# A change to a kernel

A Trainium2 kernel in raw Bass. Each change is traced through the code before it is run; then its result is given, and at the end why.

## The inputs

From the reference program:

~~~python
D_MODEL = 1024
BATCH = 1
SEQ = 1024
DEPTH = 1
MIX_WIDTH = D_MODEL
GLA_HEADS = 4
GLA_WIDTH = MIX_WIDTH // 2
GLA_DV = GLA_WIDTH // GLA_HEADS
GLA_DK = GLA_DV // 2
GLA_RANK = 16
GLA_TAU = 16.0
HG_HEADS = 4
HG_WIDTH = MIX_WIDTH - GLA_WIDTH
HG_DK = HG_WIDTH // HG_HEADS
HG_DV = HG_DK
CHUNK = 64
IN_SIZES = (GLA_HEADS * GLA_DK, GLA_HEADS * GLA_DK, GLA_WIDTH, GLA_WIDTH, GLA_RANK,
            HG_WIDTH, HG_WIDTH, HG_WIDTH, HG_WIDTH)
IN_COLS = GLA_HEADS * GLA_DK * 2 + GLA_WIDTH * 2 + GLA_RANK + HG_WIDTH * 4
N_GROUPS = 4
EXPERTS_PER_GROUP = 8
N_EXPERTS = N_GROUPS * EXPERTS_PER_GROUP
EXPERT_FF = D_MODEL // 4
TOP_K = 2
EPS = 1e-6
kernel_name = "hymba_gla_hgrn2_hmoe_adaln"
_drawn_inputs = setup_inputs
def setup_inputs(seed: int = 0) -> dict:
    key = jax.random.key(seed)
    ks = jax.random.split(key, 24)
    f32 = jnp.float32
    def nrm(k, shape, fan_in, mult=1.0):
        return jax.random.normal(k, shape, f32) * (mult * fan_in ** -0.5)
    L, D = DEPTH, D_MODEL
    return {
        "x": jax.random.normal(ks[0], (BATCH, SEQ, D), f32),
        "c": jax.random.normal(ks[1], (BATCH, D), f32),
        "w_ada": nrm(ks[2], (L, D, 6 * D), D, 0.5),
        "b_ada": 0.02 * jax.random.normal(ks[3], (L, 6 * D), f32),
        "norm1_g": 1.0 + 0.02 * jax.random.normal(ks[4], (L, D), f32),
        "w_in": nrm(ks[5], (L, D, IN_COLS), D),
        "gla_w_a2": nrm(ks[6], (L, GLA_RANK, GLA_HEADS * GLA_DK), GLA_RANK),
        "gla_b_a": 0.1 * jax.random.normal(ks[7], (L, GLA_HEADS * GLA_DK), f32),
        "gla_norm_g": 1.0 + 0.02 * jax.random.normal(ks[8], (L, GLA_DV), f32),
        "hg_norm_g": 1.0 + 0.02 * jax.random.normal(ks[9], (L, HG_DV), f32),
        "hg_lb_logits": 0.1 * jax.random.normal(ks[10], (L + 1, HG_WIDTH), f32),
        "w_out": nrm(ks[11], (L, MIX_WIDTH, D), MIX_WIDTH),
        "norm2_g": 1.0 + 0.02 * jax.random.normal(ks[12], (L, D), f32),
        "w_rg": nrm(ks[13], (L, D, N_GROUPS), D),
        "b_rg": 0.01 * jax.random.normal(ks[14], (L, N_GROUPS), f32),
        "w_re": nrm(ks[15], (L, D, N_EXPERTS), D),
        "b_re": 0.01 * jax.random.normal(ks[16], (L, N_EXPERTS), f32),
        "w_exp_gate": nrm(ks[17], (L, N_EXPERTS, D, EXPERT_FF), D),
        "w_exp_up": nrm(ks[18], (L, N_EXPERTS, D, EXPERT_FF), D),
        "w_exp_down": nrm(ks[19], (L, N_EXPERTS, EXPERT_FF, D), EXPERT_FF),
        "w_ada_final": nrm(ks[20], (D, 2 * D), D, 0.5),
        "b_ada_final": 0.02 * jax.random.normal(ks[21], (2 * D,), f32),
        "norm_f_g": 1.0 + 0.02 * jax.random.normal(ks[22], (D,), f32),
    }
def setup_inputs(seed=0):
    import zlib
    import numpy as np
    out = dict(_drawn_inputs(seed))
    spreads = {}
    factors = {'norm1_g': 5.477,
     'gla_b_a': 5.729,
     'gla_norm_g': 8.0,
     'hg_norm_g': 8.0,
     'hg_lb_logits': 4.004,
     'norm2_g': 5.421,
     'b_rg': 8.0,
     'b_re': 8.0,
     'norm_f_g': 8.839,
     'b_ada_final': 2.698}
    for name, (base, spread) in spreads.items():
        noise = np.random.default_rng([zlib.crc32(name.encode()), seed]).standard_normal(out[name].shape)
        drawn = base * np.exp(spread * noise) if base else spread * noise
        out[name] = __import__('jax').numpy.asarray(drawn.astype(out[name].dtype))
    for name, factor in factors.items():
        out[name] = (out[name] * factor).astype(out[name].dtype)
    return out
~~~

## The kernel

This version passes the check below. Parts that the changes do not touch are left out, as marked.

~~~python
from contextlib import ExitStack
import concourse.bass as bass
from concourse import mybir
F32 = mybir.dt.float32
F32R = mybir.dt.float32r
BF16 = mybir.dt.bfloat16
I32 = mybir.dt.int32
U32 = mybir.dt.uint32
U8 = mybir.dt.uint8
ALU = mybir.AluOpType
ACT = mybir.ActivationFunctionType
AX = mybir.AxisListType.X
P = 128
EPS = 1e-6
C = 96
BIG = 1e30
GMIN = -40.0
LEVELS = [64, 32, 16, 8, 4]
NL = len(LEVELS)
KB = 1024
BASE = 16512
def layer_kernel(nc, x, c, w_ada, b_ada, norm1_g, w_in, gla_w_a2, gla_b_a, gla_norm_g, hg_norm_g,
                 hg_lb_logits, w_out, norm2_g, w_rg, b_rg, w_re, b_re, w_exp_gate, w_exp_up,
                 w_exp_down, w_ada_final, b_ada_final, norm_f_g, out):
    T, D = x.shape[1], x.shape[2]
    NT = T // P
    KD = D // P
    HALF = 512
    NE, FF = w_exp_gate.shape[1], w_exp_gate.shape[3]
    NG = w_rg.shape[2]
    EG = NE // NG
    FB = FF // P
# ... lines 33 to 38 left out
    KS, KC = 6, 2
    NCH = KS // KC
    assert T & (T - 1) == 0
    GLA_UNITS, HG_UNITS = 2, 4
    UNITS = GLA_UNITS + HG_UNITS
# ... lines 44 to 87 left out
        if is_gla(u):
            return ["v0", "v1"] if i < NT // 2 else ["g0", "g1"]
        return ["g0", "v0"]
    ADA = {"sh1": (0, 0), "sc1": (0, D), "gt1": (0, 2 * D), "sh2": (0, 3 * D), "sc2": (0, 4 * D),
           "gt2": (0, 5 * D), "shf": (1, 0), "scf": (1, D)}
# ... lines 93 to 101 stand in the diff
        return UNIT_ADA[u + 1] if u + 1 < UNITS else None
    def row_jobs(v):
        return [("row", v, 0), ("row", v, 1)] if v else []
    SLOTS = 5
    OVERFLOW_STEPS = (26, 28)
# ... lines 107 to 143 left out
    ITEMS = NL + 3
    with ExitStack() as ctx:
# ... lines 146 to 191 left out
        XL = at("XL", 136, [P, NL, T])
# ... lines 193 to 206 left out
        MASK = at("MASK", 200.5, [P, NL + 1, P], U8)
        GT2B = at("GT2B", 201.25, [P, D])
# ... lines 209 to 246 left out
        XGTH = at("XGTH", 120, [P, 2, KS, C], F32R)
        XGTL = at("XGTL", 124.5, [P, 2, KS, C], F32R)
# ... lines 249 to 251 left out
        GU_AT, DN_AT = [64, 0, 16, 48, 136], [80, 32, 40, 88, 152]
# ... lines 253 to 255 left out
        WDN = [at(f"WDN{s}", o, [P, FB, D]) for s, o in enumerate(DN_AT)]
        XG = at("XG", 104, [P, 2, D])
        ATTH = at("ATTH", 130.5, [P, FB, C], F32R)
        ATTL = at("ATTL", 131.25, [P, FB, C], F32R)
        SIL = at("SIL", 132, [C, FF])
        ATT = at("ATT", 133, [C, FF])
        SILX = at("SILX", 132, [P, FB, C])
        ATTX = at("ATTX", 133, [P, FB, C])
        WDL = [at(f"WDL{s}", o, [P, FB, D], F32R) for s, o in enumerate(DN_AT)]
        WDH = [at("WDH0", 184, [P, FB, D], F32R), at("WDH1", 176, [P, FB, D], F32R)]
# ... lines 266 to 317 left out
        PS = ctx.enter_context(nc.psum_tensor("PS", [P, 8 * HALF], F32))
# ... lines 319 to 332 left out
        GU = [PS[:, (2 + i) * HALF:(3 + i) * HALF] for i in range(2)]
        YP = [PS[:, (4 + 2 * i) * HALF:(6 + 2 * i) * HALF] for i in range(2)]
# ... lines 335 to 345 left out
        gain_d = nc.dram_tensor("ada_gains", [6, D], F32, kind="Internal").ap()
# ... lines 347 to 357 left out
        gt2_in = sem("gt2_in")
# ... lines 359 to 415 left out
        nx_ready = sem("nx_ready")
# ... lines 417 to 421 left out
        wexp_in = [sem(f"wexp_in{s}") for s in range(SLOTS)]
        wdn_in = [sem(f"wdn_in{s}") for s in range(SLOTS)]
# ... lines 424 to 426 left out
        atth_ready = sem("atth_ready")
        xg_in = [sem(f"xg_in{s}") for s in range(2)]
# ... lines 429 to 437 left out
        att_ready = sem("att_ready")
        y_ready = sem("y_ready")
        y_ev = sem("y_ev")
# ... lines 441 to 468 left out
        def _(sp):
            def load_x(g):
                sp.dma_start(XR[:, 2 * g:2 * g + 2, :], x_rows[:, 2 * g:2 * g + 2, :]).then_inc(x_in[g], 16)
            def load_early(v):
                for k in range(KD):
# ... lines 474 to 476 left out
                    elif n >= 8:
                        sp.wait_ge(ast_used, SCALE_SLICES.index(k) + 1)
                    sp.dma_start(AST[:, n % 8, :], ada_slice(v, k)).then_inc(slab_in[n % 8], 16)
            def load_chunk(n):
                slot, col = chunk_slot[n], chunk_col[n]
                sp.dma_start(WF[:, slot, :, :], win[:, :, col:col + P]).then_inc(w_raw[slot], 16)
# ... lines 483 to 511 left out
            sp.wait_ge(e_mul, ITEMS * UNITS)
# ... lines 513 to 525 left out
            def load_gate_up(e, s, done):
                sp.dma_start(WGU[s][:, 0], expert_of(w_exp_gate, e).rearrange("a (p k) f -> p (a k) f", k=KD)).then_inc(done, 16)
                sp.dma_start(WGU[s][:, 1], expert_of(w_exp_up, e).rearrange("a (p k) f -> p (a k) f", k=KD)).then_inc(done, 16)
            def load_down(e, s, done):
                sp.dma_start(WDN[s][:, :, :], expert_of(w_exp_down, e).rearrange("a (j p) n -> p (a j) n", p=P)).then_inc(done, 16)
            def load_expert(e, s, done, done_down):
                load_gate_up(e, s, done)
                load_down(e, s, done_down)
            sp.wait_ge(wo_ready, NT)
            load_expert(1, 1, wexp_in[1], wdn_in[1])
            load_down(2, 2, wdn_in[2])
            for t in range(NT - 1):
                if t == 4:
                    sp.wait_ge(wo_ready, NT + 4)
                    load_gate_up(0, 0, wexp_in[0])
                if t == 6:
                    sp.wait_ge(wo_ready, NT + 6)
                    load_down(0, 0, wdn_in[0])
                sp.wait_ge(xn_ready, t + 1)
                sp.dma_start(xn_d[t * P:(t + 1) * P, :], XN[:, t % 2, :]).then_inc(xn_st[t % 2], 16)
                if t < LENT:
                    sp.dma_start(x1_d[t], X1[:, t, :]).then_inc(x1_st, 16)
            sp.wait_ge(wo_ready, 2 * NT)
            load_gate_up(2, 2, wexp_in[2])
            load_expert(3, 3, wexp_in[3], wdn_in[3])
# ... lines 551 to 557 stand in the diff
            for n in range(SLOTS, NE):
                sp.wait_ge(gu_ready, n - SLOTS + 1)
                load_gate_up(n, n % SLOTS, wexp_in[n % SLOTS])
                if SLOTS < n <= DOWN_LATE:
                    load_down_next(n - 1)
                if n >= DOWN_LATE:
                    load_down_next(n)
            sp.wait_ge(gu_ready, NE - 2)
            sp.wait_ge(y_ready, NE - 2)
            for t in range(LENT):
                sp.dma_start(X1[:, t, :], x1_d[t]).then_inc(x_in[t // 2], 16)
            sp.wait_ge(y_ready, NE)
            sp.wait_ge(nx_ready, 1)
            nx = sp.value_load(NXI[:, :], min_val=0, max_val=NX)
            with sp.If(nx > 0):
                sp.sem_inc(x_go, 1)
                with sp.Fori(0, NX) as i:
                    with sp.If(nx > i):
                        sp.wait_ge(x_go, i + 1)
                        e = sp.value_load(XE[:, bass.ds(i, 1)], min_val=0, max_val=NE - 1)
                        load_expert(e, 1, xw_in, xw_in)
# ... lines 579 to 593 left out
        def _(pool):
# ... lines 595 to 624 left out
            def store_gain(i, row, g):
                pool.wait_ge(gain_ready, i + 1)
                pool.dma_start(gain_d[row:row + 1, :].rearrange("a (p k) -> p (a k)", k=KD), g[:]).then_inc(gain_st, 16)
# ... lines 628 to 632 left out
            pool.dma_start(GT1B[:], gain_d[0:1, :].to_broadcast([P, D])).then_inc(gt1_in, 16)
# ... lines 634 to 637 left out
            pool.dma_start(XN[:, 0, :], gain_d[4:5, :].to_broadcast([P, D])).then_inc(gt1_in, 16)
            pool.dma_start(XN[:, 1, :], gain_d[5:6, :].to_broadcast([P, D])).then_inc(gt1_in, 16)
            pool.wait_ge(ot_st[2], 16 * 4)
            pool.dma_start(BR[:, 0:NG], b_rg.to_broadcast([P, NG])).then_inc(later_in, 16)
            pool.dma_start(BR[:, NG:], b_re.to_broadcast([P, NE])).then_inc(later_in, 16)
# ... lines 643 to 658 left out
            def gather(n):
                if n >= 2:
                    pool.wait_ge(t_ready, n - 1)
                pool.indirect_dma_start(
                    out=XG[0:C, n % 2, :], out_offset=None, in_=xn_d,
                    in_offset=bass.IndirectOffsetOnAxis(ap=IDXG[:, n:n + 1], axis=0),
                    bounds_check=T - 1, oob_is_err=False).then_inc(xg_in[n % 2], 16)
            def scatter(n):
                pool.wait_ge(y_ev, n + 1)
# ... lines 668 to 679 left out
            pool.wait_ge(nx_ready, 1)
            nx = pool.value_load(NXI[:, :], min_val=0, max_val=NX)
            with pool.If(nx > 0):
# ... lines 683 to 689 left out
                with nc.allow_non_contiguous_dma(reason="one index a slot"):
# ... lines 691 to 715 left out
        def _(act):
# ... lines 717 to 737 left out
            for t in range(4):
                A(XR[:, t, :], XR[:, t, :], ACT.Copy, scale=RR[:, t:t + 1]).then_inc(xr_ready, 1)
            act.wait_ge(table_zero, 16)
            def high(u, name):
                n = chunk_at[(u, name)]
                slot = chunk_slot[n]
                act.wait_ge(w_raw[slot], 16 * chunk_slot[0:n + 1].count(slot))
                A(WH[:, slot], WF[:, slot], ACT.Copy).then_inc(wh_ready, 1)
# ... lines 746 to 760 left out
            def item(u, i):
                if i == NL + 1:
                    act.wait_ge(b_ready, 2 * u + 2)
                else:
                    act.wait_ge(e_sub, (ITEMS - 1) * u + min(i, NL + 1) + 1)
# ... lines 766 to 775 left out
            def k_evac(u, name, half):
# ... lines 777 to 779 left out
                if u >= 2 and name in "qk":
                    act.wait_ge(e_mul, ITEMS * (u - 1))
                if name == "q":
                    dk = P // heads(u)
                    A(Q[:, u % 2, hs], src, ACT.Copy, scale=float(dk) ** -0.5).then_inc(f, 1)
                elif name == "k":
                    A(K[:, u % 2, hs], src, ACT.Copy).then_inc(f, 1)
                elif name == "ga":
                    A(GA[:, hs], src[0:2 * RANK, :], ACT.Copy).then_inc(f, 1)
# ... lines 789 to 800 left out
            def log_gate(u):
# ... lines 802 to 804 left out
                else:
# ... lines 806 to 809 left out
                    act.wait_ge(e_mul, ITEMS * (u - 1))
# ... lines 811 to 814 left out
            def gv_evac(u, i):
# ... lines 816 to 818 left out
                tiles, part = slice(2 * (i % 4), 2 * (i % 4) + 2), i // 4
                dst = GVB[:, tiles, 2 * P * part:2 * P * (part + 1)] if is_gla(u) else GVH[:, tiles, :]
                A(dst, src.rearrange("p (t n) -> p t n", t=2), ACT.Copy).then_inc(f, 1)
# ... lines 822 to 824 left out
            def row_evac(r):
# ... lines 826 to 829 left out
                for half in range(2):
                    f = evac(("row", UNIT_ADA[r], half))
                    n = number[("row", UNIT_ADA[r], half)]
                    A(AROW[r][:, half * HALF:(half + 1) * HALF], PJ[n % 2][0:1, :], ACT.Copy).then_inc(f, 1)
# ... lines 834 to 845 left out
            def wo_high(v, half=0):
                act.wait_ge(slab_in[v], 16 * (half + (4 if v < 7 else 3)))
                A(WOH[:, half, v, :], WOR[:, half, v, :], ACT.Copy).then_inc(wo_high_ready, 1)
            def ot_high(v):
                act.wait_ge(slab_in[v], 64)
                A(OTH[:, :, v, :], OTR[v][:].rearrange("p (t n) -> p t n", t=NT), ACT.Copy).then_inc(wo_high_ready, 1)
            x_evac(0, range(1))
            high(0, "k")
# ... lines 854 to 862 left out
            A(WGS[:, :, 0:RANK], WGA[:], ACT.Copy).then_inc(wg_high, 1)
# ... lines 864 to 873 left out
            def heads_evac(u, h, g):
# ... lines 875 to 878 left out
                if u == UNITS - 1:
                    A(OTH[:, 4 * g:4 * g + 4, vb, :], PJ[number[job] % 2].rearrange("p (t n) -> p t n", t=4), ACT.Copy,
# ... lines 881 to 885 left out
                A(OTS[i % 3][:], PJ[number[job] % 2], ACT.Copy, scale=gain).then_inc(f, 1)
                act.wait_ge(f, number[job] // 2 + 1)
                act.dma_start(ot_d[vb, :, g * HALF:(g + 1) * HALF], OTS[i % 3][:]).then_inc(ot_st[i % 3], 16)
            its = {u: [lambda u=u, i=i: item(u, i) for i in range(ITEMS)] for u in range(UNITS)}
# ... lines 890 to 892 left out
            for i in range(NL):
                its[0][i]()
# ... lines 895 to 897 left out
            for u in range(UNITS):
                rest = its[u][NL:] if is_gla(u) else []
# ... lines 900 to 915 left out
                for g in range(2):
                    f = evac(("khT", u, g))
                    A(KH[:, 4 * g:4 * g + 4, :], PJ[number[("khT", u, g)] % 2].rearrange("p (t n) -> p t n", t=4),
                      ACT.Copy).then_inc(f, 1)
# ... lines 920 to 927 left out
                for n in range(first_step[u], first_step[u + 1]):
                    _, t, h = steps[n]
                    act.wait_ge(o_ready, n + 1)
                    A(O[:, h, t, :], OP[n % 2], ACT.Copy)
# ... lines 932 to 960 left out
                if u + 1 < UNITS:
                    if is_gla(u + 1):
                        gv_evac(u + 1, 0)
                    first_single = u == GLA_UNITS - 1
                    for i, e in enumerate(its[u + 1][:NL]):
                        e()
                        if first_single and i == 1:
                            act.wait_ge(og_ready, gated(u) - 2)
                            gv_evac(u + 1, 0)
                    if not is_gla(u + 1) and not first_single:
                        act.wait_ge(og_ready, gated(u))
                    for _, i in gv_jobs(u + 1):
                        if first_single and 1 <= i <= 2:
                            act.wait_ge(og_ready, gated(u) - 2 + i)
                        if not ((is_gla(u + 1) or first_single) and i == 0):
                            gv_evac(u + 1, i)
# ... lines 977 to 986 stand in the diff
                    ot_high(4)
                    wo_high(5)
                    ot_high(5)
                for h in range(1 if u == GLA_UNITS - 1 else nh):
                    for g in range(2):
# ... lines 992 to 996 left out
            def route_exps(g):
                hs = slice(g * NT // 2, (g + 1) * NT // 2)
# ... lines 999 to 1008 left out
            def square_half(t, half):
                hs = slice(half * HALF, (half + 1) * HALF)
                act.wait_ge(x1_ready, wo_order.index((t, half)) + 1)
                chain(A(SQS[:], X1[:, t, hs], ACT.Square, accum_out=SS[:, half * NT + t:half * NT + t + 1]))
                if half == 0:
                    chain(A(TA[:, NT + t:NT + t + 1], SS[:, t:t + 1], ACT.Copy, scale=1.0 / D, bias=EPS))
# ... lines 1015 to 1017 left out
            def block_order(dst, src):
                return A(dst.rearrange("p (k n) -> p k n", k=KD), src.rearrange("p (n k) -> p k n", k=KD), ACT.Copy)
            def row_blocks(t, half):
                if half == 0 and t >= 2:
                    act.wait_ge(xn_st[t % 2], 16 * (t // 2))
                ns = slice(half * P // 2, (half + 1) * P // 2)
                A(XN[:, t % 2, :].rearrange("p (k n) -> p k n", k=KD)[:, :, ns],
                  X1[:, t, half * HALF:(half + 1) * HALF].rearrange("p (n k) -> p k n", k=KD), ACT.Copy).then_inc(ss2, 1)
            def x1_evac(t, halves_=(0, 1)):
                if t >= 1:
                    act.wait_ge(pj_ready, number[("lg", t - 1)] + 1)
                for half in halves_:
                    f = evac(("x1T", t, half))
                    A(X1T[:, 4 * half:4 * half + 4, :], PJ[number[("x1T", t, half)] % 2].rearrange("p (k n) -> p k n", k=4),
                      ACT.Copy).then_inc(f, 1)
# ... lines 1033 to 1056 left out
            def rows_high(n):
                par = n % 2
# ... lines 1059 to 1061 left out
                A(XGTH[:, par, 0:4], TP[:, 0, 0:4 * C].rearrange("p (k n) -> p k n", k=4), ACT.Copy)
                A(XGTF[:, par], TP[:, 1, (KS - 4) * C:4 * C].rearrange("p (k n) -> p k n", k=KD - KS), ACT.Copy)
                A(XGTH[:, par, 4:KS], TP[:, 1, 0:(KS - 4) * C].rearrange("p (k n) -> p k n", k=KS - 4),
                  ACT.Copy).then_inc(xgth_ready, 1)
            def weights_high(n, part):
                if part == 0:
                    act.wait_ge(wexp_in[n % SLOTS], 32 * (n // SLOTS + 1))
                    if n >= 2:
                        act.wait_ge(gu_ready, n - 1)
                elif n >= 1:
                    act.wait_ge(wg_used, 2 * n - 2 + part)
                A(WGH[(NCH * n + part) % 4][:], WGU[n % SLOTS][:, :, KC * part:KC * part + KC, :],
# ... lines 1074 to 1080 stand in the diff
                    act.wait_ge(y_ready, n - 1)
                A(WDH[n % 2][:], WDN[n % SLOTS][:], ACT.Copy).then_inc(wdh_ready, 1)
            def expert_step(n):
                if n + 1 < NE:
                    rows_high(n + 1)
# ... lines 1086 to 1091 left out
                A(SIL[:], GU[n % 2][0:C, 0:FF], ACT.Silu).then_inc(sil_ready, 1)
                if n + 1 < NE:
                    weights_high(n + 1, NCH - 1)
                    down_high(n + 1)
            for part in range(NCH):
                if part == NCH - 1:
                    act.wait_ge(gain_st, 96)
                    for i in range(2):
# ... lines 1100 to 1112 stand in the diff
            act.wait_ge(nx_ready, 1)
            for k in range(2):
                for t in range(NT):
                    last = A(DIAG[:, k, t, :], IDENT[:], ACT.Copy, scale=WPAIR[:, k, t:t + 1])
            last.then_inc(diag_ready, 1)
            nx = act.value_load(NXI[:, :], min_val=0, max_val=NX)
            with act.If(nx > 0):
                with act.Fori(0, NX) as i:
                    with act.If(nx > i):
                        act.wait_ge(xgu, i + 1)
                        A(SILX[:], GU[0][:, 0:FB * C].rearrange("p (j c) -> p j c", j=FB), ACT.Silu).then_inc(xsil, 1)
                        act.wait_ge(xyev, i + 1)
                        A(TOCK[:], RR[:, 0:1], ACT.Copy)
# ... lines 1126 to 1136 left out
        def _(v_):
# ... lines 1138 to 1175 left out
            def shift_column(part):
                ks = slice(part * KD // 2, (part + 1) * KD // 2)
# ... lines 1178 to 1205 left out
            def last_shift_slice():
                k = KD - 1
                v_.wait_ge(slab_in[k], 32)
                for part in range(2):
                    ks = slice(part * KD // 2, (part + 1) * KD // 2)
# ... lines 1211 to 1217 left out
            def masks():
# ... lines 1219 to 1226 left out
                link(V.tensor_tensor(MASK[:, NL, :], MT1[:], MT2[:], ALU.mult))
# ... lines 1228 to 1231 left out
            def low(u, name):
                n = chunk_at[(u, name)]
                slot = chunk_slot[n]
                v_.wait_ge(wh_ready, n + 1)
                V.tensor_tensor(WL[:, slot], WF[:, slot], WH[:, slot].bitcast(F32), ALU.subtract).then_inc(wl_ready, 1)
            def lows(u, pair):
                for name, _ in pair:
                    low(u, name)
            def x_low(g, blocks=range(KD)):
                hs = slice(g * HALF, (g + 1) * HALF)
# ... lines 1242 to 1257 left out
            low(0, "q")
            x_low(0, range(1))
            low(0, "k")
# ... lines 1261 to 1277 left out
            def sub(u, i):
# ... lines 1279 to 1285 left out
                elif i == NL:
                    b_ = B[:].rearrange("p (c s) -> p c s", s=4)
                    V.tensor_tensor(BA[:].rearrange("p (c s) -> p c s", s=4), b_,
                                    b_[:, :, 1:2].to_broadcast([P, T // 4, 4]), ALU.subtract).then_inc(e_sub, 1)
                elif i == NL + 2:
                    b_ = B[:].rearrange("p (c s) -> p c s", s=P)
                    V.tensor_tensor(kht(u)[:].rearrange("p (c s) -> p c s", s=P),
                                    b_[:, :, P - 1:P].to_broadcast([P, NT, P]), b_, ALU.subtract).then_inc(e_sub, 1)
            def mul(u, i):
                v_.wait_ge(e_exp, ITEMS * u + i + 1)
# ... lines 1296 to 1515 left out
            def choose(g, parts=(0, 1)):
                hs = slice(g * TH, (g + 1) * TH)
# ... lines 1518 to 1526 left out
                if 0 in parts:
# ... lines 1528 to 1534 left out
                    link(V.scalar_tensor_tensor(out=em.rearrange("p t (g e) -> p t g e", g=NG),
                                                in0=ohg.rearrange("p t (g a) -> p t g a", a=1).to_broadcast([P, TH, NG, EG]), scalar=BIG,
# ... lines 1537 to 1557 left out
            def one_hots(g):
                hs = slice(g * TH, (g + 1) * TH)
# ... lines 1560 to 1566 left out
                V.tensor_tensor(ROH[g][:], bc_t(RIO[:], C, NT), picked.rearrange("p (j a) -> p j a", a=1).to_broadcast([P, NT, C]),
# ... lines 1568 to 1634 left out
            def extra_experts():
                link(V.tensor_tensor(CMP[:], XINC[0:1, :].rearrange("p (a e) -> p a e", a=1).to_broadcast([1, NX, NE]),
                                     XS[:].rearrange("p (x a) -> p x a", a=1).to_broadcast([1, NX, NE]), ALU.is_le))
                link(V.tensor_reduce(XEF[:], CMP[:], AX, ALU.add))
                link(V.tensor_scalar(XE[:], XEF[:], float(NE - 1), None, ALU.min))
                V.tensor_copy(NXI[:], XINC[0:1, NE - 1:NE]).then_inc(nx_ready, 1)
# ... lines 1641 to 1649 left out
            def rows_low(n):
                par = n % 2
                v_.wait_ge(xgth_ready, n + 1)
                V.tensor_tensor(XGTL[:, par, 0:4], TP[:, 0, 0:4 * C].rearrange("p (k n) -> p k n", k=4),
                                XGTH[:, par, 0:4].bitcast(F32), ALU.subtract)
                V.tensor_tensor(XGTL[:, par, 4:KS], TP[:, 1, 0:(KS - 4) * C].rearrange("p (k n) -> p k n", k=KS - 4),
                                XGTH[:, par, 4:KS].bitcast(F32), ALU.subtract).then_inc(xgt_ready, 1)
            def weights_low(n, c):
                v_.wait_ge(wgh_ready, NCH * n + c + 1)
                ks = slice(KC * c, KC * c + KC)
                V.tensor_tensor(WGL[n % SLOTS][:, :, ks, :], WGU[n % SLOTS][:, :, ks, :],
# ... lines 1661 to 1664 left out
            def extra_mul():
                V.tensor_tensor(ATTX[:], SILX[:], GU[0][:, FB * C:2 * FB * C].rearrange("p (j c) -> p j c", j=FB),
                                ALU.mult).then_inc(xatt, 1)
            def y_evac(par, done):
                V.tensor_tensor(halves(YB[0:C, par, :]), halves(YP[par][0:C, :]), halves(GT2B[0:C, :]), ALU.mult).then_inc(done, 1)
            def output_rows(n):
                v_.wait_ge(y_ready, n + 1)
                if n >= 2:
                    v_.wait_ge(y_st[n % 2], 16 * (n // 2))
# ... lines 1674 to 1680 stand in the diff
                    output_rows(n - 2)
                if n >= 1:
                    weights_low(n, NCH - 1)
                v_.wait_ge(wdh_ready, n + 1)
                V.tensor_tensor(WDL[n % SLOTS][:], WDN[n % SLOTS][:], WDH[n % 2][:].bitcast(F32), ALU.subtract)
                if n + 1 < NE:
                    rows_low(n + 1)
                if n >= 1:
                    activation_low(n - 1)
                if n + 1 < NE:
                    weights_low(n + 1, 0)
                if n in OVERFLOW_STEPS:
# ... lines 1693 to 1699 stand in the diff
                    weights_low(n + 1, 1)
            extra_counts()
            for part in range(NCH):
                weights_low(0, part)
            rows_low(0)
            extra_offsets()
            extra_slots()
            for n in range(NE):
# ... lines 1708 to 1721 stand in the diff
                V.tensor_single_scalar(IDXG[:, NE:], IDX[:, NE:], PLANE - 1, op=ALU.bitwise_and).then_inc(xtab_ready, 1)
                with v_.Fori(0, NX) as i:
                    with v_.If(nx > i):
                        v_.wait_ge(xt_ready, i + 1)
                        extra_rows()
# ... lines 1727 to 1757 left out
        def _(pe):
            MM, TR = nc.tensor.matmul, nc.tensor.transpose
# ... lines 1760 to 1767 left out
            def column_sums(ps, rows, weight, blocks=range(KD)):
                for k in blocks:
                    last = MM(ps[:, k:k + 1], rows[:, k], weight, start=True, stop=True)
                last.then_inc(col_ready, 1)
            def unread(count, ps):
                for _ in range(count):
                    MM(ps, IDENT[:], XR[:, 0, 0:HALF], start=True, stop=True)
            def row_job(v, summed, count):
                pe.wait_ge(summed, count)
                for half in range(2):
                    ps = begin(("row", v, half))
                    MM(ps[0:1, :], ONESF[:, 0:1], ACC[:, half * HALF:(half + 1) * HALF], start=True,
                       stop=True).then_inc(pj_ready, 1)
            def x_transposes(g, blocks):
                pe.wait_ge(xr_ready, 4 * g + 4)
                for k in blocks:
# ... lines 1784 to 1786 left out
                    elif X_BANK[i] in X_BANK[:i]:
# ... lines 1788 to 1815 left out
            def product(ps, wh, wl, xh, xl, first, last):
                MM(ps, wh, xh, start=first, stop=False)
                MM(ps, wh, xl, start=False, stop=False)
                return MM(ps, wl, xh, start=False, stop=last)
            def unread_levels(count):
                for _ in range(count):
                    MM(PJ[0], IDENT[:], XL[:, 0, 0:HALF], start=True, stop=True)
            def k_job(u, name, half):
                hs = slice(half * HALF, (half + 1) * HALF)
                if name == "a":
                    evacuated((0, "ga", half))
                    ps = begin((u, name, half))
                    MM(ps, WA2[:, u * P:(u + 1) * P], GA[:, hs], start=True, stop=True).then_inc(pj_ready, 1)
# ... lines 1829 to 1832 left out
                else:
                    slot = chunk(u, name)
                    ps = begin((u, name, half))
                for k in range(KD):
                    if name == "ga":
                        MM(ps, WGS[:, k, :], HT[:, k, hs], start=(k == 0), stop=False)
                        last = MM(ps, WGS[:, k, :], HL[:, k, hs], start=False, stop=(k == KD - 1))
                    else:
                        last = product(ps, WH[:, slot, k, :], WL[:, slot, k, :], HT[:, k, hs], HL[:, k, hs], k == 0, k == KD - 1)
                last.then_inc(pj_ready, 1)
            def first_jobs(half):
                hs = slice(half * HALF, (half + 1) * HALF)
                ps = {name: begin((0, name, half)) for name in "qk"}
                def passes(name, k):
# ... lines 1847 to 1849 left out
                    last = product(ps[name], WH[:, w, k, :], WL[:, w, k, :], HT[:, k, hs], HL[:, k, hs], k == 0, k == KD - 1)
# ... lines 1851 to 1860 left out
            def q_part(u, part):
                half, first = part // 4, KD // 4 * (part % 4)
                hs = slice(half * HALF, (half + 1) * HALF)
                slot = chunk(u, "q")
                ps = begin((u, "q", half)) if part % 4 == 0 else PJ[number[(u, "q", half)] % 2]
                for k in range(first, first + KD // 4):
                    last = product(ps, WH[:, slot, k, :], WL[:, slot, k, :], HT[:, k, hs], HL[:, k, hs],
# ... lines 1868 to 1874 left out
            def gv_half(u, i, tt):
# ... lines 1876 to 1878 left out
                ts = slice((2 * (i % 4) + tt) * P, (2 * (i % 4) + tt + 1) * P)
# ... lines 1880 to 1948 left out
            for u in range(UNITS):
# ... lines 1950 to 1956 left out
                pe.wait_ge(e_mul, ITEMS * (u + 1))
# ... lines 1958 to 2001 left out
            def out_product(t, half, v, first, last):
                ts = slice(t * P, (t + 1) * P)
                return product(wo_bank(t, half), OTH[:, t, v, :], OTL[v][:, ts], WOH[:, half, v, :], WOL[:, half, v, :], first, last)
            pe.wait_ge(o_free, len(steps))
            for v in range(8):
# ... lines 2007 to 2016 left out
                if v == 6:
# ... lines 2018 to 2020 left out
                    MM(ps[:, 0:NG + NE], ONES[:], SHR[:], start=True, stop=True).then_inc(pj_ready, 1)
# ... lines 2022 to 2028 left out
            def warm(count):
                for _ in range(count):
                    MM(WB[0], IDENT[:], X1[:, NT - 1, 0:HALF], start=True, stop=True)
            for kind, i, *part in out_order[1:]:
# ... lines 2033 to 2045 left out
                elif kind == "x1T":
                    transpose_x1(i)
                elif kind == "tab":
# ... lines 2049 to 2051 left out
                    for j in range(NT):
                        last = MM(TAB[0:C, 0:2 * NE], ROH[i][:, j, :], EID[i][:, j, :], start=(i == 0 and j == 0),
# ... lines 2054 to 2056 left out
                elif kind == "lg":
# ... lines 2058 to 2060 left out
                    for k in range(KD):
                        last = MM(ps[:, 0:W], X1T[:, k, :], WRT[:, k, :], start=(k == 0), stop=(k == KD - 1))
                    last.then_inc(pj_ready, 1)
                else:
# ... lines 2065 to 2067 left out
                    last = MM(ps[:, 0:4 * NE], UT[:], MB[:, lo * NE:hi * NE], start=True, stop=False)
                    for j in range(1, hi):
                        a = max(lo, j)
                        last = MM(ps[:, (a - lo) * NE:4 * NE], ONEB[:], MB[:, (a - j) * NE:(hi - j) * NE],
                                  start=False, stop=(j == hi - 1))
                    if i == 1:
                        for t in range(NT):
                            last = MM(ps[:, 4 * NE:5 * NE], ONEB[:], MB[:, t * NE:(t + 1) * NE],
# ... lines 2076 to 2080 left out
            def xg_transposes(slot, done):
                for k in range(KD):
                    last = TR(TP[:, k // 4, (k % 4) * C:(k % 4 + 1) * C], XG[0:C, slot, k * P:(k + 1) * P], IDENT[0:C, 0:C])
                last.then_inc(done, 1)
            def gate_up(n):
                par, slot = n % 2, n % SLOTS
                ps = GU[par][0:C, :].rearrange("p (m f) -> p m f", m=2)
                pe.wait_ge(wexp_in[slot], 32 * (n // SLOTS + 1))
                pe.wait_ge(xgt_ready, n + 1)
                for k in range(KS, KD):
                    MM(ps, XGTF[:, par, k - KS, :], WGU[slot][:, :, k, :], start=(k == KS), stop=False)
                if n == 1:
                    turn_activation(0)
                for c in range(NCH):
                    pe.wait_ge(wgl_ready, NCH * n + c + 1)
                    for i in range(KC):
                        k = KC * c + i
                        wh, wl = WGH[(NCH * n + c) % 4][:, :, i, :], WGL[slot][:, :, k, :]
                        MM(ps, XGTH[:, par, k, :], wh, start=False, stop=False)
                        MM(ps, XGTH[:, par, k, :], wl, start=False, stop=False)
                        last = MM(ps, XGTL[:, par, k, :], wh, start=False, stop=(k == KS - 1))
# ... lines 2102 to 2104 left out
            def extra_gate_up(slot, done):
                for m in range(2):
                    for j in range(FB):
                        col = (m * FB + j) * C
                        for k in range(KD):
                            last = MM(GU[0][:, col:col + C], WGU[slot][:, m, k, j * P:(j + 1) * P],
                                      XGTX[:, k, :], start=(k == 0), stop=(k == KD - 1))
                last.then_inc(done, 1)
            def extra_down(slot, done):
                for half in range(2):
                    for j in range(FB):
                        last = MM(YP[0][0:C, half * HALF:(half + 1) * HALF], ATTX[:, j, :],
                                  WDN[slot][:, j, half * HALF:(half + 1) * HALF], start=(j == 0), stop=(j == FB - 1))
                last.then_inc(done, 1)
            def split_down(par, slot, done):
                for half in range(2):
                    hs = slice(half * HALF, (half + 1) * HALF)
                    for j in range(FB):
                        last = product(YP[par][0:C, hs], ATTH[:, j, :], ATTL[:, j, :], WDH[par][:, j, hs],
                                       WDL[slot][:, j, hs], j == 0, j == FB - 1)
                last.then_inc(done, 1)
            def turn_activation(n):
                pe.wait_ge(att_mul, n + 1)
                for j in range(FB):
                    last = TR(GU[n % 2][:, j * C:(j + 1) * C], ATT[:, j * P:(j + 1) * P], IDENT[0:C, 0:C])
                last.then_inc(att_turned, 1)
            def down(n):
                pe.wait_ge(att_ready, n + 1)
# ... lines 2133 to 2138 stand in the diff
                    pe.wait_ge(xgt_ready, n + 1)
                    xg_transposes((n + 1) % 2, t_ready)
                if n >= 2:
                    turn_activation(n - 1)
# ... lines 2143 to 2149 stand in the diff
            warm(2)
            for n in range(NE):
                expert_step(n)
            def last_down():
                par, slot = (NE - 1) % 2, (NE - 1) % SLOTS
                columns = [(YP[par][0:C, half * HALF:(half + 1) * HALF], slice(half * HALF, (half + 1) * HALF))
                           for half in range(2)]
                pe.wait_ge(att_ready, NE - 1)
                pe.wait_ge(atth_ready, NE)
# ... lines 2159 to 2172 stand in the diff
                with pe.Fori(0, NX) as i:
                    with pe.If(nx > i):
                        pe.wait_ge(xxg_in, 16 * i + 16)
                        xg_transposes(0, xt_ready)
                        pe.wait_ge(xw_in, 48 * i + 48)
                        pe.wait_ge(xxgt, i + 1)
# ... lines 2179 to 2183 left out
            def residual_sum(t, half):
                if t < LENT:
                    pe.wait_ge(x_in[t // 2], 80)
                MM(YS[t % 4][:, half, :], IDENT[:], X1[:, t, half * HALF:(half + 1) * HALF], start=True, stop=False)
            for _ in range(2):
                MM(SQ[:, 0:HALF], IDENT[:], X1[:, NT - 1, 0:HALF], start=True, stop=True)
            pe.wait_ge(y_ev, NE)
# ... lines 2191 to 2194 left out
            for t in range(NT):
# ... lines 2196 to 2201 left out
                elif t >= 4:
# ... lines 2203 to 2206 left out
                for k in range(2):
                    if t == 0 and k == 1:
                        pe.wait_ge(yg_in[0], 16)
                    for half in range(2):
                        last = MM(YS[t % 4][:, half, :], DIAG[:, k, t, :], YG[t][:, k, half * HALF:(half + 1) * HALF],
# ... lines 2212 to 2231 left out
~~~

## The check

Each version is built for the chip and then run in the instruction-level simulator with its race detector on. The run must end, and the outputs must be finite and agree with the reference within bounds. A version can fail by a data race, a semaphore race, a deadlock, NaN or inf, wrong values, a read of memory that it has not written, or a refusal by the build. The simulator fills memory that was never written with NaN and refuses most reads of bytes that still belong to an earlier tile. The race detector takes semaphore waits and drains, with what follows from them, as order. Queue order serves between TensorE's matmuls and transposes, except in the row-tile case below; on another engine it does not order a compute instruction's write after an earlier compute instruction's read, whatever the distance. It also counts as data races, when nothing orders them, two engines on one PSUM bank and 32-partition quadrant, reads included; two matmuls from different row tiles of one tiling mode into one bank and quadrant; and two Pool instructions in which different Q7 cores both read or both write the same 16 partitions, the cores being counted from each operand's start partition. A wait on an engine's compute instruction covers its earlier compute instructions. Most reads of SBUF or PSUM bytes last written under another tensor's name are refused, padding included.

## Change 1, to the kernel above

~~~diff
--- before.py
+++ after.py
@@ -93,9 +93,9 @@
     EARLY = ["sc1", "sh1"]
     UNIT_ADA = ["gt1", "sh2", "sc2", "gt2", "shf", "scf"]
     ROW_STEP = {0: 4, 1: 4}
-    SLICE_STEPS = {0: [1, 5, 5, 11, 11, 13, 13, 15, 15], 1: [5, 5, 9, 11, 11, 13, 13],
+    SLICE_STEPS = {0: [1, 5, 5, 11, 11, 13, 15, 15, 15], 1: [5, 5, 9, 11, 11, 13],
                    2: [0, 1, 6, 7], 3: [0, 1, 6, 7], 4: [], 5: []}
-    SLICES_BETWEEN = {1: 1, 2: 4, 3: 4}
+    SLICES_BETWEEN = {1: 2, 2: 4, 3: 4}
     def gated(u):
         return u + 1 if u < GLA_UNITS - 1 else u + 3
     def unit_row(u):
@@ -551,7 +551,9 @@
             sp.wait_ge(x1_st, 16 * LENT)
             sp.wait_ge(pj_ready, number[("x1T", LENT - 1, 1)] + 1)
             sp.wait_ge(xg_in[0], 16)
-            load_expert(4, 4, wexp_in[4], wdn_in[4])
+            load_gate_up(4, 4, wexp_in[4])
+            sp.wait_ge(xg_in[0], 32)
+            load_down(4, 4, wdn_in[4])
             def load_down_next(n):
                 sp.wait_ge(y_ready, n - SLOTS + 1)
                 load_down(n, n % SLOTS, wdn_in[n % SLOTS])
@@ -977,10 +979,11 @@
                         if u < UNITS - 2 and i < 2:
                             high(u + 2, k_chunks(u + 2)[i][0])
                         if i == 2 and not is_gla(u + 1):
-                            for e in its[u + 1][NL:NL + 2 if first_single else ITEMS]:
+                            for e in its[u + 1][NL:NL + 1 if first_single else ITEMS]:
                                 e()
                     if first_single:
                         heads_evac(u, 0, 0)
+                        its[u + 1][NL + 1]()
                         its[u + 1][NL + 2]()
                 if u == UNITS - 1:
                     wo_high(4)
@@ -1074,7 +1077,8 @@
                   ACT.Copy).then_inc(wgh_ready, 1)
             def activation_high(n):
                 act.wait_ge(att_turned, n + 1)
-                A(ATTH[:], GU[n % 2][:, 0:FB * C].rearrange("p (j c) -> p j c", j=FB), ACT.Copy).then_inc(atth_ready, 1)
+                A(ATTH[:] if n < NE - 1 else XGTH[:, 0, 0:FB], GU[n % 2][:, 0:FB * C].rearrange("p (j c) -> p j c", j=FB),
+                  ACT.Copy).then_inc(atth_ready, 1)
             def down_high(n):
                 act.wait_ge(wdn_in[n % SLOTS], 16 * (n // SLOTS + 1))
                 if n >= 2:
@@ -1100,13 +1104,12 @@
                         act.wait_ge(xn_st[i], 16 * NT // 2)
                     act.wait_ge(tab_ready, 1)
                 weights_high(0, part)
+            act.dma_start(GT2B[:], gain_d[1:2, :].to_broadcast([P, D])).then_inc(gt2_in, 16)
             A(TOCK[:], RR[:, 0:1], ACT.Silu)
             down_high(0)
             rows_high(0)
             for n in range(NE):
                 expert_step(n)
-                if n == 0:
-                    act.dma_start(GT2B[:], gain_d[1:2, :].to_broadcast([P, D])).then_inc(gt2_in, 16)
             activation_high(NE - 1)
             for i, dst in ((3, GSF), (2, SHF)):
                 act.dma_start(dst[:], gain_d[i:i + 1, :].to_broadcast([P, D])).then_inc(rows_in, 16)
@@ -1674,7 +1677,8 @@
                 y_evac(n % 2, y_ev)
             def activation_low(n):
                 v_.wait_ge(atth_ready, n + 1)
-                V.tensor_tensor(ATTL[:], GU[n % 2][:, 0:FB * C].rearrange("p (j c) -> p j c", j=FB), ATTH[:].bitcast(F32),
+                low, high = (ATTL[:], ATTH[:]) if n < NE - 1 else (XGTL[:, 0, 0:FB], XGTH[:, 0, 0:FB])
+                V.tensor_tensor(low, GU[n % 2][:, 0:FB * C].rearrange("p (j c) -> p j c", j=FB), high.bitcast(F32),
                                 ALU.subtract).then_inc(att_ready, 1)
             def expert_step(n):
                 if n >= 2:
@@ -1693,7 +1697,6 @@
                     picked_slot(OVERFLOW_STEPS.index(n))
                 if n == NE - 1:
                     pair_weights()
-                    extra_experts()
                 v_.wait_ge(sil_ready, n + 1)
                 V.tensor_tensor(ATT[:], SIL[:], GU[n % 2][0:C, FF:2 * FF], ALU.mult).then_inc(att_mul, 1)
                 if n + 1 < NE:
@@ -1708,14 +1711,16 @@
                 expert_step(n)
                 if n == 1:
                     v_.wait_ge(gt2_in, 16)
+            activation_low(NE - 1)
+            extra_experts()
             output_rows(NE - 2)
-            activation_low(NE - 1)
             v_.wait_ge(y_st[1], 16 * (NE // 2 - 1))
             v_.wait_ge(last_half_ready, 1)
             V.tensor_tensor(YB[0:C, 1, 0:HALF], YP[1][0:C, 0:HALF], GT2B[0:C, 0:HALF], ALU.mult)
             v_.wait_ge(y_ready, NE)
             V.tensor_tensor(YB[0:C, 1, HALF:D], YP[1][0:C, HALF:D], GT2B[0:C, HALF:D], ALU.mult).then_inc(y_ev, 1)
             v_.wait_ge(y_st[0], 16 * (NE // 2))
+            v_.wait_ge(nx_ready, 1)
             nx = v_.value_load(NXI[:, :], min_val=0, max_val=NX)
             with v_.If(nx > 0):
                 v_.wait_ge(table2_st, 16 * (2 * NT + 1))
@@ -2133,6 +2138,18 @@
                 if n >= 2:
                     pe.wait_ge(y_ev, n - 1)
                 split_down(n % 2, n % SLOTS, y_ready)
+            def down_around_turn(n):
+                par, slot = n % 2, n % SLOTS
+                pe.wait_ge(att_ready, n + 1)
+                pe.wait_ge(y_ev, n - 1)
+                for half in range(2):
+                    hs = slice(half * HALF, (half + 1) * HALF)
+                    for j in range(FB):
+                        last = product(YP[par][0:C, hs], ATTH[:, j, :], ATTL[:, j, :], WDH[par][:, j, hs],
+                                       WDL[slot][:, j, hs], j == 0, j == FB - 1)
+                    if half == 0:
+                        turn_activation(n + 1)
+                last.then_inc(y_ready, 1)
             def expert_step(n):
                 if n + 1 < NE:
                     pe.wait_ge(xg_in[(n + 1) % 2], 16 * ((n + 1) // 2 + 1))
@@ -2143,7 +2160,9 @@
                 if n >= 2:
                     pe.wait_ge(att_ready, n - 1)
                 gate_up(n)
-                if n >= 1:
+                if n == NE - 1:
+                    down_around_turn(n - 1)
+                elif n >= 1:
                     down(n - 1)
             pe.wait_ge(xg_in[0], 16)
             xg_transposes(0, t_ready)
@@ -2159,14 +2178,13 @@
                 pe.wait_ge(y_ev, NE - 2)
                 for ps, hs in columns:
                     for j in range(FB):
-                        MM(ps, ATTH[:, j, :], WDH[par][:, j, hs], start=(j == 0), stop=False)
-                        MM(ps, ATTH[:, j, :], WDL[slot][:, j, hs], start=False, stop=False)
+                        MM(ps, XGTH[:, 0, j, :], WDH[par][:, j, hs], start=(j == 0), stop=False)
+                        MM(ps, XGTH[:, 0, j, :], WDL[slot][:, j, hs], start=False, stop=False)
                 pe.wait_ge(att_ready, NE)
                 for (ps, hs), done in zip(columns, (last_half_ready, y_ready)):
                     for j in range(FB):
-                        last = MM(ps, ATTL[:, j, :], WDH[par][:, j, hs], start=False, stop=(j == FB - 1))
+                        last = MM(ps, XGTL[:, 0, j, :], WDH[par][:, j, hs], start=False, stop=(j == FB - 1))
                     last.then_inc(done, 1)
-            turn_activation(NE - 1)
             last_down()
             nx = pe.value_load(NXI[:, :], min_val=0, max_val=NX)
             with pe.If(nx > 0):
~~~

### Trace

1. The hunks in order.
- a: `SLICE_STEPS` and `SLICES_BETWEEN`, the schedule of ada slices.
- b: SP splits the load of expert 4; its down half waits `xg_in[0]` for 32.
- c: ACT issues item NL+1 of unit 2 after `heads_evac(u, 0, 0)`.
- d: `activation_high(31)` writes `XGTH[:, 0, 0:FB]` instead of `ATTH`.
- e: the `GT2B` DMA on ACT is issued before `down_high(0)`.
- f: `activation_low(31)` reads XGTH and writes XGTL, parity 0.
- g: `extra_experts()` leaves DVE `expert_step(31)`.
- h: the DVE tail becomes `activation_low(31)`, `extra_experts()`, `output_rows(30)`, and gains a wait on `nx_ready`.
- i: PE gets `down_around_turn`, used in step 31 for expert 30.
- j: `last_down` reads XGTH/XGTL, and the separate `turn_activation(NE - 1)` before it goes.

2. Hunk a. Unit 0 keeps 9 entries, unit 1 goes from 7 to 6, and the between-count of unit 1 goes from 1 to 2. The total is 9+7+1 = 17 before and 9+6+2 = 17 after, so no slice is lost. The consumer of these tables is left out; its buffer timing cannot be followed here.

3. Hunk b. Can the new wait block SP for ever? `xg_in[0]` reaches 32 when gather(2) lands. That gather waits `t_ready` for 1, which `xg_transposes(0, t_ready)` on PE gives after `xg_in[0]` reaches 16. Experts 0 to 3 have their loads issued earlier on SP, so nothing there needs expert 4. Can gather(4) also meet this wait? It waits `t_ready` for 3, hence the transposes of expert 2, which themselves need 32. One in-flight gather per parity keeps the value clear. WDN[4] occupies 152 to 160 KiB; a later wait only delays its write.

4. Hunk c. For u = 1 the items of unit 2 still go out as 5, 6, 7, so the `e_exp` numbering is kept. Could `heads_evac(1, 0, 0)` need something behind item 6? By i = 2 ACT has waited `og_ready` for `gated(1)` = 4. The evacuation also stood ahead of item 7 before, so PE cannot need all of `e_mul` first. Whether DVE stalls in `mul(2, 6)` ahead of work the heads job needs lies in left-out lines; nothing printed shows it.

5. Hunk e. `GT2B` sits at 201.25 and is 4 KiB. ACT waits `gain_st` for 96 in the last part of the loop just above, so the gains are in DRAM. DVE waits `gt2_in` after step 1, before its first use in `output_rows(0)` at step 2. Earlier users of those bytes are not printed.

6. Hunks d and f, write after read. XGTH parity 0 last holds the rows of expert 30. PE reads them in `gate_up(30)`; DVE reads them in `rows_low(30)`, which raises `xgt_ready` to 31, and PE waits for that. ACT writes XGTH only after `att_turned` = 32, from PE transposes issued after `gate_up(31)`. The wait covers PE's earlier matmuls and, through them, the DVE read. XGTL is written by DVE after `atth_ready` = 32, which carries the same chain. Shapes agree: [128, 2, 96] on every side, in F32R tensors of the same name. Expert 31 uses parity 1, so `rows_high(31)` does not collide.

7. Hunk i. In step 31 PE runs `gate_up(31)` into GU[1], then `down_around_turn(30)`: par 0, slot 0, `att_ready` 31, `y_ev` 29. The latter means expert 28 has left YP[0], as required. The first half goes to bank 4, then `turn_activation(31)` waits `att_mul` for 32 and transposes into bank 3.
Can DVE reach `att_mul` 32? Its step 31 needs `y_ready` 30 (expert 29, done in PE step 30), `atth_ready` 31 and `sil_ready` 32, which needs only `gate_up(31)`. No wait asks for `y_ready` 31 there, so no cycle arises. ACT's and DVE's reads of GU[1] precede `att_mul` 32, so bank 3 is free. The second half then raises `y_ready` to 31.

8. Hunk j, operands. `last_down` has par 1, slot 1; it waits `att_ready` 31, `atth_ready` 32 and `y_ev` 30. The last comes from `output_rows(29)` in DVE step 31. The XGTH products then have their data, and the XGTL products wait `att_ready` 32. WDL[1] was written by DVE before `att_mul` 32, which PE has waited for. Values and groups are right.

9. Hunks g and h: who reads what `extra_experts()` writes? It ends with `V.tensor_copy(NXI[:], ...).then_inc(nx_ready, 1)`. Readers:
- SP: `sp.wait_ge(nx_ready, 1)` precedes its load.
- Pool: `pool.wait_ge(nx_ready, 1)` precedes its load.
- ACT: `act.wait_ge(nx_ready, 1)` precedes DIAG and its load.
- DVE: the added `v_.wait_ge(nx_ready, 1)`.
- PE: `last_down()` is followed directly by `nx = pe.value_load(NXI[:, :], min_val=0, max_val=NX)`, with no `nx_ready` wait.

10. Does another wait cover the PE load? Before the change NXI was written in DVE step 31 ahead of `V.tensor_tensor(ATT[:], ...).then_inc(att_mul, 1)`; PE's wait on `att_mul` 32 covered it. Now the DVE order is: ATT multiply (`att_mul` 32), `activation_low(31)` (`att_ready` 32), then `extra_experts()`. PE's newest DVE wait is `att_ready` 32, raised just before `extra_experts()` starts. `y_ev` is waited only to 30, from step 31. The first later DVE increment, `y_ev` 31 in `output_rows(30)`, is not waited for before the load. So the write of NXI and PE's read have no order. The architecture page of the Trainium skill says engines run in parallel and synchronize only through semaphores; four or so matmuls after `att_ready` 32 are no order against five DVE instructions.

11. Could the outcome show differently? If PE arrives first, it loads an unwritten count; if DVE does, the value is right by luck. Either way the pair is unordered on every schedule. Left-out placements (DIAG, GSF, SHF against XGTH) are unsettled but not needed.

12. Weighing: a to f, i and j hold as far as printed. Moving `extra_experts()` behind the last increment PE waits on leaves the NXI load on PE unordered with its DVE write. The forecast is a data race on NXI, with an unwritten read as the lesser possibility.

Verdict before the run: it fails with a data race (chance of passing: 5 in 100).

### Result

The version read memory that it had not written, or went out of bounds.

~~~text
RuntimeError: Attempt to read data for sbuf tensor NXI_233 (id: 190) accessed memory that's potentially conflicting with
  - MASK_122 (line 147, 
~~~

## Trying a fix

Steps 9 and 10 found this fault: PE's `value_load` of `NXI` has no wait on `nx_ready`. The message names `NXI_233`, whose bytes still conflict with the earlier tensor `MASK_122`, so a reader came before the write in `extra_experts()`. The other printed readers wait already.

~~~diff
--- before.py
+++ after.py
@@ -2187,4 +2187,5 @@
                     last.then_inc(done, 1)
             last_down()
+            pe.wait_ge(nx_ready, 1)
             nx = pe.value_load(NXI[:, :], min_val=0, max_val=NX)
             with pe.If(nx > 0):
~~~

`nx_ready` rises on the `NXI` copy itself, so PE can load only after the write. DVE reaches that copy after `activation_low(31)`, which needs only `atth_ready` 32, and PE has already supplied the transposes for it; no cycle arises. The semaphore gains one more waiter and no increment. The remaining risk is a second fault hidden by this stop, such as an overlap of `XGTH` or `XGTL` with a tensor whose placement is left out. Chance of passing: 80 in 100.

The patched version passed the check.

The pass confirms that the wait cures the fault: PE's load now follows the copy into `NXI`. The patched version was not run on a chip. Only the overlap of that load with `extra_experts()` is given up; the change stays whole. Moving the call back before the ATT multiply of step 31 would also mend it, but would undo hunk g. No hunk was tested alone, so none is proven singly.

## Why change 1 failed

The deciding rule is the check's: most reads of SBUF or PSUM bytes last written under another tensor's name are refused, and PE's `value_load` of `NXI` was such a read. Before the change, PE's wait on `att_mul` for 32 in `turn_activation(NE - 1)` covered the write.

A chip would be harmed too: the Trainium skill's architecture page says engines synchronize only through semaphores, so PE could take a stale count and run the wrong branch (not run).

The trace in hindsight. Steps 9 and 10 found the right place, and the patched version bears them out. Step 11 left the order of arrival open. The false step is 12, which put the race first with the unwritten read as "the lesser possibility". The missing order is certain, but that it would be reported before the refused read was assumed without checking.

The printed code favoured PE: after `att_ready` 32 it has four matmuls to issue, while DVE has three linked instructions to do ahead of the copy into NXI. The PSUM page of the Trainium skill also says that the sequencer waits only for earlier instructions to be dispatched; that `value_load` is a sequencer instruction is inferred. No earlier write of NXI is printed, so an early load is likely to meet the refusal at once.

Step 10 has two slips. Its "five DVE instructions" is a miscount, since `extra_experts()` has four. Its "first later DVE increment, `y_ev` 31" passes over `nx_ready`, raised earlier by the copy, and that is the increment PE now waits on. The trace named no second fault.

To carry over. When a producer is moved behind the last increment a consumer engine waits on, check that every engine's load of its result has a wait that covers it. If the consumer is likely to arrive first and the bytes had no earlier write under that name, expect the refused read.
